# A change to a kernel

A Trainium2 kernel in raw Bass. Each change is traced through the code before it is run; then its result is given, and at the end why.

## The inputs

From the reference program:

~~~python
D_MODEL = 1024
BATCH = 1
SEQ = 256
DEPTH = 2
HEAD_DIM = 64
ROPE_DIM = HEAD_DIM // 4
ROPE_THETA = 500000.0
NORM_EPS = 1e-6
Q_BLOCK = 128
D_FF = 4 * D_MODEL
A_HEADS = 8
A_NOPE = HEAD_DIM - ROPE_DIM
A_KV_RANK = 256
IDX_HEADS = 8
IDX_DIM = 64
TOPK_MAX = 256
B_HEADS = 8
C_HEADS = 16
C_KV_GROUPS = 2
C_HPG = C_HEADS // C_KV_GROUPS
CMP_LEN = 32
CMP_STRIDE = 16
CMP_HIDDEN = 2 * HEAD_DIM
SEL_LEN = 64
SEL_N_MAX = 16
WINDOW = 512
N_BRANCH = 3
FORCE_SCORE = 1e4
AB_WIDTHS = (A_HEADS * HEAD_DIM, A_KV_RANK, ROPE_DIM, IDX_HEADS * IDX_DIM, IDX_DIM, IDX_HEADS,
             B_HEADS * HEAD_DIM, B_HEADS * HEAD_DIM, B_HEADS * HEAD_DIM, B_HEADS)
AB_IN = sum(AB_WIDTHS)
C_WIDTHS = (C_HEADS * HEAD_DIM,) + (C_KV_GROUPS * HEAD_DIM,) * 6 + (C_HEADS * N_BRANCH,)
C_IN = sum(C_WIDTHS)
MIX_WIDTH_AB = (A_HEADS + B_HEADS) * HEAD_DIM
MIX_WIDTH_C = C_HEADS * HEAD_DIM
N_EVEN = (DEPTH + 1) // 2
N_ODD = DEPTH // 2
DEPTH_2 = 1
N_MIXERS = 2
EXPAND = 2
EPS = 1e-6
def setup_inputs(seed=0):
    out = dict(first_inputs(seed))
    for name, value in second_inputs(seed + 1).items():
        if name != "x":
            out[name + "_2"] = value
    return out
def setup_inputs(seed=0):
    import zlib
    import numpy as np
    out = dict(_drawn_inputs(seed))
    spreads = {}
    factors = {'a_kv_norm': 8.0,
     'a_kidx_norm': 3.246,
     'c_b_gate': 4.165,
     'c_pe_k': 21.963,
     'c_pe_v': 8.0,
     'l0_norm_g_2': 3.899,
     'l0_q_norm_g_2': 8.0,
     'l0_k_norm_g_2': 8.0,
     'l0_lam_q1_2': 8.0,
     'l0_lam_k1_2': 8.0,
     'l0_lam_q2_2': 32.544,
     'l0_lam_k2_2': 26.04,
     'l0_head_norm_g_2': 23.799}
    for name, (base, spread) in spreads.items():
        noise = np.random.default_rng([zlib.crc32(name.encode()), seed]).standard_normal(out[name].shape)
        drawn = base * np.exp(spread * noise) if base else spread * noise
        out[name] = __import__('jax').numpy.asarray(drawn.astype(out[name].dtype))
    for name, factor in factors.items():
        out[name] = (out[name] * factor).astype(out[name].dtype)
    return out
~~~

## The kernel

This version passes the check below. Parts that the changes do not touch are left out, as marked.

~~~python
from contextlib import ExitStack
import numpy as np
import concourse.bass as bass
from concourse import mybir
F32 = mybir.dt.float32
F32R = mybir.dt.float32r
ALU = mybir.AluOpType
ACT = mybir.ActivationFunctionType
AX = mybir.AxisListType
P = 128
SEQ = 256
T = SEQ // P
# ... lines 13 to 22 left out
A_HEADS = B_HEADS = IDX_HEADS = 8
# ... lines 24 to 29 left out
C_HEADS = 16
# ... lines 31 to 48 left out
RAW = 5
SPLIT = 4
LEAD = 3
# ... lines 52 to 56 left out
U_QB = U_KV + 2
U_KB = U_QB + 4
U_VB = U_KB + 4
U_ABO = U_VB + 4
U_M0 = U_ABO + 8
# ... lines 62 to 65 left out
U_CK = U_CMP + 4
U_CQ2 = U_CK + 4
U_CO = U_CQ2 + 4
U_M1 = U_CO + 8
# ... lines 70 to 74 left out
assert UPS % RAW == UPS % SPLIT == 0 and 2 * TPP == UPS and TPP * PASSES == FT - 2
# ... lines 76 to 108 left out
def constants():
# ... lines 110 to 128 left out
    for half in range(2):
        c[:, C_HALF + half] = q // HD == half
# ... lines 131 to 139 left out
        self.eng, self.sem, self.n = eng, sem, 0
# ... lines 141 to 148 left out
    i, before = step
    return at(before * per + n, i, per)
def program(nc, x, stream, consts_d, cols_d, rows_d, sel_d, out):
    with ExitStack() as ctx:
        def sb(name, shape, dt=F32):
            return ctx.enter_context(nc.sbuf_tensor(name, shape, dt))
        def sem(name):
            return ctx.enter_context(nc.semaphore(name))
        raw = sb("raw", [P, RAW, UW])
# ... lines 158 to 183 left out
        hr = sb("hr", [P, 2, SEQ])
        hq = sb("hq", [P, 2, SEQ])
        hh = sb("hh", [P, 2, SEQ], F32R)
        hl = sb("hl", [P, 2, SEQ], F32R)
        st = sb("st", [P, 160])
        mx = sb("mx", [P, 64, T])
        nb = sb("nb", [P, 64, T])
        su = sb("su", [P, 64, T])
        rs = sb("rs", [P, 64, T])
        cf = sb("cf", [P, 64, T])
        abias = sb("abias", [P, KEYS])
        work = sb("work", [P, KEYS])
        held = sb("held", [P, 1])
        eps = sb("eps", [P, 2])
        m8 = sb("m8", [P, T, 8])
        sml = sb("sml", [P, 640])
        acc = [ctx.enter_context(nc.psum_tensor(f"acc{i}", [P, 512], F32)) for i in range(4)]
        pair = [ctx.enter_context(nc.psum_tensor(f"pair{i}", [P, 512], F32)) for i in range(2)]
        ptp = ctx.enter_context(nc.psum_tensor("ptp", [P, 512], F32))
        misc = ctx.enter_context(nc.psum_tensor("misc", [P, 512], F32))
        x_in = sem("x_in")
        id_in, c_in, sel_in = sem("id_in"), sem("c_in"), sem("sel_in")
        landed = [sem(f"landed{i}") for i in range(RAW)]
        w_hi, w_lo, w_used = sem("w_hi"), sem("w_lo"), sem("w_used")
        pool_const = sem("pool_const")
        zero_set = sem("zero_set")
        h_done = sem("h_done")
        turned, hi_out, lo_out = sem("turned"), sem("hi_out"), sem("lo_out")
        sq_done, rstd_done = sem("sq_done"), sem("rstd_done")
        ev_act, ev_dve = sem("ev_act"), sem("ev_dve")
        half_summed = sem("half_summed")
        fin_squared, fin_summed = sem("fin_squared"), sem("fin_summed")
        z_turned, z_act, z_dve = sem("z_turned"), sem("z_act"), sem("z_dve")
        z_cross, z_summed, sqr_done = sem("z_cross"), sem("z_summed"), sem("sqr_done")
        hid_hi, hid_lo = sem("hid_hi"), sem("hid_lo")
        act_c, dve_c, pool_c = sem("act_c"), sem("dve_c"), sem("pool_c")
        roped = sem("roped")
        a_stat, a_rstd = sem("a_stat"), sem("a_rstd")
        c_turned, c_hi, c_lo = sem("c_turned"), sem("c_hi"), sem("c_lo")
        dve_prep, act_prep, pe_prep = sem("dve_prep"), sem("act_prep"), sem("pe_prep")
        q_hi, q_lo = sem("q_hi"), sem("q_lo")
# ... lines 225 to 273 left out
        def pe_group(pe, g, u0, n, w, k0=0, block_b=None, free=None, after=None, ready=None, close=True, late=False):
            for uu in range(n):
# ... lines 276 to 301 left out
                else:
                    for kk in range(2):
                        k = k0 + 2 * uu + kk
                        for t in range(T):
                            ts = slice(t * P, (t + 1) * P)
                            ws = slice(kk * GW, kk * GW + w)
# ... lines 308 to 313 left out
        def pe_turn_block(pe, b, src, ccs=range(4)):
            for cc in ccs:
                q = 4 * b + cc
                if q >= 2:
                    pe.wait_ge(lo_out, q - 1)
                for c in range(2):
                    for t in range(T):
                        f = (2 * cc + c) * P
# ... lines 322 to 331 left out
        def pe_scores(m, qi, ki, half, keys=None, moff=0):
            b = slice(64 * half, 64 * half + 64)
# ... lines 334 to 354 left out
        def act_split(act, u, i=None):
            act.wait_ge(landed[u % RAW], at(16 * (u // RAW + 1), i, 16 * UPS // RAW))
            if u >= SPLIT:
                act.wait_ge(w_used, at(u - SPLIT + 1, i, UPS))
            nc.scalar.activation(wh[:, u % SPLIT, :], raw[:, u % RAW, :], ACT.Copy).then_inc(w_hi, 1)
        def dve_split(dve, u, i=None):
            dve.wait_ge(w_hi, at(u + 1, i, UPS))
            nc.vector.tensor_tensor(wl[:, u % SPLIT, :], raw[:, u % RAW, :],
                                    wh[:, u % SPLIT, :].bitcast(F32), ALU.subtract).then_inc(w_lo, 1)
        def act_turn_block(act, b, gain=None, ccs=range(4), k0=0):
            for cc in ccs:
                q = 4 * b + cc
                act.wait_ge(turned, q + 1)
                dst = xh[:, k0 + 2 * cc:k0 + 2 * cc + 2, :]
# ... lines 369 to 371 left out
                else:
                    for c in range(2):
                        last = nc.scalar.activation(dst[:, c, :], src[:, c, :], ACT.Copy,
                                                    scale=col[:, gain + 2 * cc + c:gain + 2 * cc + c + 1])
                last.then_inc(hi_out, 1)
        def dve_turn_block(dve, b, gain=None, ccs=range(4), k0=0):
            for cc in ccs:
                q = 4 * b + cc
                dve.wait_ge(hi_out, q + 1)
                dst = xl[:, k0 + 2 * cc:k0 + 2 * cc + 2, :]
                hi = xh[:, k0 + 2 * cc:k0 + 2 * cc + 2, :].bitcast(F32)
# ... lines 383 to 385 left out
                else:
                    for c in range(2):
                        last = nc.vector.scalar_tensor_tensor(
                            out=dst[:, c, :], in0=src[:, c, :],
                            scalar=col[:, gain + 2 * cc + c:gain + 2 * cc + c + 1],
# ... lines 391 to 516 left out
        STEPS_AB = A_HEADS // 2 + B_HEADS // 2
        FOX = B_HEADS // 2
        STEPS_C = C_HEADS
# ... lines 520 to 524 left out
        def own(g):
            return slice(64 * g, 64 * g + 64), slice(64 - 64 * g, 128 - 64 * g)
        def c_q_half(z, g, rows):
            return c_q(4 * z, 4)[rows, g::2, :]
        def c_q_bank(z):
            return (pair[Z_C % 2], pair[(Z_C + 1) % 2], acc[3], acc[3])[z]
        KC_AT, VC_AT = 320, 352
        def cmp_bank(half):
            return acc[2 + half][:, :].rearrange("p (t h a n) -> p t h a n", t=T, h=HPG, a=2)
        FLOOR = -1e20
        def ab_bank(st, a, t):
            t_, k0, n = TK[t]
            return (pair, acc)[a][st % 2][:, k0:k0 + n]
        def c_bank(st, t):
            return (pair, acc)[t][st % 2][:, 0:2 * (t + 1) * P]
        def c_pt(st, a):
            return (pt, pt2)[st % 2][:, a, :]
        def c_mix(st):
            return hr[:, st % 2, :].rearrange("p (a t d) -> p a t d", a=2, t=T)
        def c_stat(tile, st):
            return tile[:, 2 * st:2 * st + 2, :]
        WAKE = 11
# ... lines 547 to 556 stand in the diff
            nc.sync.dma_start(row[:, :], rows_d).then_inc(c_in, 16)
            with sp.Fori(0, UNITS // RAW - 1) as lap:
                for r in range(RAW):
                    sp.wait_ge(w_lo, lap * RAW + (r + 1))
                    load(r, lap * RAW + (r + RAW))
            for u in range(UNITS // RAW * RAW, UNITS):
                sp.wait_ge(w_lo, u - RAW + 1)
                load(u % RAW, u)
            for i, (half, t, c0, n) in enumerate(LAST_PIECES):
                sp.wait_ge(h_done, H_END - 3 + i)
                nc.sync.dma_start(out[t][:, c0:c0 + n], h[:, t, c0:c0 + n]).then_inc(stored, 16)
            sp.wait_ge(stored, 16 * len(LAST_PIECES))
        @block.tensor
        def _(pe):
            mm = nc.tensor.matmul
            def blocks(z0, blks, js, ready):
                for j in js:
                    ready(j)
# ... lines 575 to 586 left out
            def turn_h(b, h0, cc):
                pe.wait_ge(h_done, h0 + 2 * (cc // 2) + 2)
                pe_turn_block(pe, b, h, (cc,))
            def mlp(f0, u0, b, h0, next_b, next_h0):
                def up(f, u, i=None, blocks_k=range(KD)):
# ... lines 592 to 595 left out
                    for k in blocks_k:
                        if f == 0 and k % 2 == 0:
                            pe.wait_ge(lo_out, 4 * b + k // 2 + 1)
                        ks = slice(k * P, (k + 1) * P)
# ... lines 600 to 607 left out
                def down_part(f, u, half, tiles=range(T), opens=False):
                    ws = slice(half * 512, (half + 1) * 512)
                    for t in tiles:
                        ts = slice(t * P, (t + 1) * P)
                        last = mm3(acc[2 * half + t][:, :], hh[:, f % 2, ts], hl[:, f % 2, ts],
# ... lines 613 to 629 left out
                    up(f + 2, u0 + 2 + 2 * f)
                    down(f, u0 + 3 + 2 * f)
                with pe.Fori(0, PASSES - 1) as i:
                    for f in range(TPP, 2 * TPP):
                        up(f + 2, u0 + 2 + 2 * f, i)
                        down(f, u0 + 3 + 2 * f, i)
                u = u0 + 2 * FT - 2
                down_ready(FT - 2, u)
                down_part(FT - 2, u, 0)
                down_ready(FT - 1, u + 1)
                down_part(FT - 1, u + 1, 0).then_inc(half_summed, 1)
                down_part(FT - 2, u, 1).then_inc(w_used, 1)
                down_part(FT - 1, u + 1, 1, (0,))
                turn_h(next_b, next_h0, 0)
                down_part(FT - 1, u + 1, 1, (1,)).then_inc(w_used, 1)
                turn_h(next_b, next_h0, 1)
            def turn_rest(b, h0, uu):
                if uu < 2:
# ... lines 648 to 656 stand in the diff
                        last = nc.tensor.transpose(opening[cc][:, c * SEQ + t * P:c * SEQ + (t + 1) * P],
                                                   h[:, t, f:f + P], ident)
                last.then_inc(turned, 1)
            def turn_latent():
                pe.wait_ge(ev_act, 1)
                pe.wait_ge(ev_dve, 1)
                for c in range(2):
                    for t in range(T):
                        f = ACKV + c * P
                        last = nc.tensor.transpose(ptp[:, c * SEQ + t * P:c * SEQ + (t + 1) * P],
                                                   Y[:, t, f:f + P], ident)
                last.then_inc(c_turned, 1)
            def forget_sums():
                pe.wait_ge(dve_prep, 2)
                pe.wait_ge(pool_const, 1)
                pe.wait_ge(c_in, 32)
                mm(misc[0:8, 256:384], lsg[:, 0, :], tri, start=True, stop=True, skip_group_check=True)
# ... lines 674 to 679 left out
            def idx_scores(y):
                for t, k0, nk in TK:
                    for a, bank in enumerate((pair[y % 2], (misc, ptp)[y % 2])):
                        rows = slice(a * HD, (a + 1) * HD)
# ... lines 684 to 701 left out
            def ab_scores(st):
# ... lines 703 to 710 left out
                for t in range(T):
                    for a in range(2):
                        rows = slice(a * HD, (a + 1) * HD)
# ... lines 714 to 722 left out
            def ab_iter(it):
                if 0 <= it - DEEP < STEPS_AB:
                    turn_p(it - DEEP, 0)
                if it < STEPS_AB:
                    ab_scores(it)
                if it >= STEPS_AB:
                    mix(it - DEEP - 1, ab_values(it - DEEP - 1))
                if 0 <= it - DEEP < STEPS_AB:
                    turn_p(it - DEEP, 1)
                if DEEP < it < STEPS_AB:
# ... lines 733 to 736 left out
            def between(u):
# ... lines 738 to 760 left out
                if u == U_KB:
# ... lines 762 to 765 left out
                if u == U_KB + 2:
# ... lines 767 to 770 left out
                if u == U_KB + 3:
# ... lines 772 to 777 left out
                if u == U_VB:
# ... lines 779 to 784 left out
                if u == U_VB + 2:
# ... lines 786 to 792 left out
                if u == U_VB + 3:
# ... lines 794 to 799 left out
            for g, u0 in ((G_QB, U_QB), (G_KB, U_KB), (G_VB, U_VB)):
                pe_group(pe, g, u0, 4, GW, after=lambda uu, u0=u0: between(u0 + uu))
            for it in range(2, STEPS_AB + DEEP):
                ab_iter(it)
                if it in (STEPS_AB, STEPS_AB + 1):
                    pe_turn_block(pe, 1, o_tok, (it - STEPS_AB,))
            def ab_output(uu):
                if uu == 0:
                    mix(STEPS_AB - 1, ab_values(STEPS_AB - 1))
                    pe_turn_block(pe, 1, o_tok, (2,))
                if uu == 1:
                    pe.wait_ge(s_scaled, STEPS_AB)
                    pe_turn_block(pe, 1, o_tok, (3,))
            output_and_turn(G_ABO, U_ABO, 1, 0, ab_output)
# ... lines 814 to 829 left out
            for k in range(4):
# ... lines 831 to 833 left out
                for j in range(8):
                    ws = slice(j * P, (j + 1) * P)
                    c0 = (kv * NJ + uu * 8 + j) * CG * N_CMP
                    cs = slice(c0, c0 + CG * N_CMP)
# ... lines 838 to 843 left out
            def compressed(uu):
# ... lines 845 to 851 left out
                if uu == 2:
                    pe.wait_ge(dve_prep, 9)
                    for g in range(CG):
                        gs = slice(g * N_CMP, (g + 1) * N_CMP)
# ... lines 856 to 861 left out
            def c_scores(n):
                st = STEPS_AB + n
# ... lines 864 to 884 left out
            def c_iter(it):
                if 0 <= it - DEEP < STEPS_C:
                    turn_p(STEPS_AB + it - DEEP, 0)
                if it < STEPS_C:
# ... lines 889 to 891 left out
                if it >= STEPS_C:
                    mix(STEPS_AB + it - DEEP - 1, c_values(it - DEEP - 1))
                if 0 <= it - DEEP < STEPS_C:
                    turn_p(STEPS_AB + it - DEEP, 1)
                if DEEP < it < STEPS_C:
                    mix(STEPS_AB + it - DEEP - 1, c_values(it - DEEP - 1))
# ... lines 898 to 918 left out
                if it in (12, 14):
                    half = (14 - it) // 2
                    if half == 1:
# ... lines 922 to 924 left out
                    for t in range(T):
                        k = 2 * t + half
                        for r in range(2):
                            rows, cs = slice(64 * r, 64 * r + 64), slice(SEQ * r, SEQ * r + SEQ)
# ... lines 929 to 942 left out
            pe_group(pe, G_C + 3, U_CQ2, 4, GW, after=first_steps)
            for it in range(2, STEPS_C + DEEP):
                c_iter(it)
                if it == STEPS_C:
                    pe.wait_ge(dve_prep, 14)
                if it in (STEPS_C, STEPS_C + 1):
                    cc = it - STEPS_C
                    pe.wait_ge(c_added, 4 * cc + 4)
                    pe_turn_block(pe, 4, o_tok, (cc,))
            def c_output(uu):
                if uu == 0:
                    c_iter(STEPS_C + DEEP)
                    pe.wait_ge(c_added, 12)
                    pe_turn_block(pe, 4, o_tok, (2,))
                if uu == 1:
                    pe.wait_ge(c_added, STEPS_C)
                    pe_turn_block(pe, 4, o_tok, (3,))
            output_and_turn(G_CO, U_CO, 4, H_M0, c_output)
# ... lines 961 to 1062 left out
            def output(s):
                for half in range(2):
                    def free(half=half):
                        pe.wait_ge(ev_act, E0 + 4 * (s + 1) + half + 3)
                        pe.wait_ge(ev_dve, E0 + 4 * (s + 1) + half + 3)
                    pe_group(pe, half, l_unit(s + 1) + 16 + 2 * half, 2, GW, k0=o_block(s, 0), free=free,
                             ready=lambda uu: pe.wait_ge(l_o_lo, HPS * s + 2 * uu + 2), close=s + 1 < FAST,
                             after=lambda uu, half=half: behind(s + 1, 16 + 2 * half + uu))
            def last_output(hd, half):
                u = U_LAST + hd
                if half == 0:
                    pe.wait_ge(w_lo, u + 1)
                    pe.wait_ge(l_o_lo, HPS * FAST + hd + 1)
                k, ws = o_block(FAST, hd), slice(half * GW, (half + 1) * GW)
                for t in range(T):
                    ts = slice(t * P, (t + 1) * P)
                    last = mm3(acc[2 * half + t][:, :], xh[:, k, ts], xl[:, k, ts], wh[:, u % SPLIT, ws],
                               wl[:, u % SPLIT, ws], False, hd == HPS - 1)
                    if hd == HPS - 1:
                        last.then_inc(l_half, 1)
                if hd < HPS - 1 and half == 1:
                    last.then_inc(w_used, 1)
            project(0)
            for s in range(1, STEPS):
                project(s)
                output(s - 1)
            last_output(0, 0)
            last_output(0, 1)
            l_mix(FAST, 3)
            l_turn_output(FAST, 2)
            last_output(1, 0)
            last_output(1, 1)
            l_turn_output(FAST, 3)
            last_output(2, 0)
            last_output(2, 1)
            last_output(3, 0)
            last_output(3, 1)
# ... lines 1100 to 1106 stand in the diff
                act_split(act, u, i)
            def group(g, u0, n, dst, scale, w, view=None, i=None):
                for uu in range(n):
                    split(u0 + uu + LEAD, i)
                evac(act, g, u0 + n, 0, dst, scale, w, i, view)
            def p_first(st):
                act.wait_ge(s_turned, 2 * st + 1)
                if st >= 2:
                    act.wait_ge(s_mixed, st - 1)
                s_.activation(c_pt(st, 0), ptp[:, 0:KEYS], ACT.Copy).then_inc(s_copied, 1)
            def exponentials(st):
                nbs, sus = c_stat(nb, st), c_stat(su, st)
                pb = probs[:, st % DEEP, :]
                for first in range(2):
                    act.wait_ge(s_peaked, 2 * st + first + 1)
                    for second in range(2):
                        t, a = (second, first) if st < STEPS_AB else (first, second)
                        n = (t + 1) * P
                        c0 = t * 2 * P + a * n
                        last = s_.activation(pb[:, c0:c0 + n], pb[:, c0:c0 + n], ACT.Exp, scale=-1.0,
# ... lines 1127 to 1137 left out
            def mlp(f0, u0, n, next_b, next_gain):
                def cross(f, u_end, i=None):
# ... lines 1140 to 1142 left out
                    s_.activation(probs[:, f % 2, 0:SEQ], (ptp, misc)[f % 2][:, SEQ:2 * SEQ],
                                  ACT.Copy).then_inc(z_cross, 1)
                def high(f, u_free, i=None):
                    act.wait_ge(sqr_done, at(f0 + f + 1, i, TPP))
                    act.wait_ge(w_used, at(u_free, i, UPS))
                    s_.activation(hh[:, f % 2, :], hq[:, f % 2, :], ACT.Copy).then_inc(hid_hi, 1)
# ... lines 1149 to 1158 left out
                        high(f + 1, u, i)
                        cross(f + 2, u + 1, i)
                        split(u + 1 + LEAD, i)
                u = u0 + 2 * FT - 2
                high(FT - 1, u)
                split(u + LEAD)
                act_turn_block(act, next_b, next_gain, (0, 1))
                split(u + 1 + LEAD)
            act.wait_ge(pool_const, 1)
            s_.activation(held[:, :], mone[:, 0:1], ACT.Copy)
            for cc in range(4):
                if cc < LEAD:
                    split(cc)
                act.wait_ge(id_in, 32)
                act.wait_ge(turned, cc + 1)
                for c in range(2):
                    k = 2 * cc + c
# ... lines 1176 to 1182 stand in the diff
                for a, bank in enumerate((pair[y % 2], (misc, ptp)[y % 2])):
                    act.wait_ge(idx_scored, 2 * y + a + 1)
                    last = s_.activation(probs[:, y % 2, a * KEYS:(a + 1) * KEYS], bank[:, 0:KEYS], ACT.Relu)
                last.then_inc(idx_relu, 1)
            def turned_out(z, dst, scale=1.0):
                act.wait_ge(z_turned, z + 1)
                s_.activation(dst.rearrange("p c s -> p (c s)"), AB_Z[z][0][:, 0:dst.shape[1] * SEQ], ACT.Copy,
                              scale=scale).then_inc(z_act, 1)
            def keys_out(z, dst):
# ... lines 1192 to 1198 stand in the diff
                    act.wait_ge(rstd_done, 1)
                    evac(act, G_AB, U_QI, 0, Y[:, 0, 0:AQI], rr(N_A0), AQI)
                    act.wait_ge(ev_act, 1)
                    act.wait_ge(ev_dve, 1)
                    for t in range(T):
                        s_.activation(hr[:, t, 0:KV_RANK], Y[:, t, ACKV:ACKV + KV_RANK], ACT.Square,
                                      accum_out=ss(S_CKV)[:, t:t + 1])
                    for t in range(T):
                        last = s_.activation(work[:, t * HD:(t + 1) * HD], Y[:, t, AKI:AKI + HD], ACT.Square,
                                             accum_out=ss(S_KI)[:, t:t + 1])
                    last.then_inc(a_stat, 1)
                if u == U_QI + 1:
                    act.wait_ge(dve_prep, 1)
                    s_.activation(fe, fe, ACT.Exp, scale=-1.0).then_inc(act_c, 1)
                    act.wait_ge(act_c, 1)
                    s_.activation(fe, fe, ACT.Ln, bias=1.0).then_inc(act_prep, 1)
                if u == U_QI + 2:
                    act.wait_ge(c_turned, 1)
                    for c in range(2):
                        last = s_.activation(xh[:, KD + c, :], ptp[:, c * SEQ:(c + 1) * SEQ], ACT.Copy,
# ... lines 1219 to 1231 left out
                if u == U_QB:
                    evac(act, G_KV + 1, U_QB, 0, va[:, 0, :], rr(S_CKV), 512)
                if U_QB <= u < U_QB + 4:
                    relu(u - U_QB)
                if u == U_KB:
                    evac(act, G_QB, U_KB, 0, Y[:, 0, BQ:BQ + GW], rr(N_A0), GW)
                if u == U_KB + 1:
                    turned_out(3, QK[:, B_QA:B_QA + 2, :], SCALE)
                if u == U_KB + 3:
                    keys_out(5, QK[:, B_KA:B_KA + 2, :])
                if u == U_VB:
                    evac(act, G_KB, U_VB, 0, Y[:, 0, BK:BK + GW], rr(N_A0), GW)
                    turned_out(7, QK[:, B_QB:B_QB + 2, :], SCALE)
                if u == U_VB + 1:
                    keys_out(9, QK[:, B_KB:B_KB + 2, :])
            for it in range(1, STEPS_AB + DEEP):
                if 0 <= it - DEEP < STEPS_AB:
# ... lines 1249 to 1254 stand in the diff
                    evac(act, G_VB, U_ABO, 0, Y[:, 0, BV:BV + GW], rr(N_A0), GW)
            act.sem_inc(z_act, 2)
            output_and_turn(U_ABO, 2, G_MLP0)
            mlp(0, U_M0, N_M0, 3, G_ATTN1)
            act.wait_ge(h_done, H_M0)
            for t in range(T):
                last = s_.activation(o_tok[:, t, :], h[:, t, :], ACT.Square, accum_out=ss(N_A1)[:, t:t + 1])
                if t == 0:
                    for uu in range(2):
                        act_turn_block(act, 3, G_ATTN1, (2 + uu,))
                        split(U_C + uu + LEAD)
            last.then_inc(sq_done, 1)
            act.wait_ge(lam_done, 1)
            s_.activation(sml[:, 300:302], sml[:, 300:302], ACT.Exp).then_inc(lam_done, 1)
            for uu in range(2, 4):
                split(U_C + uu + LEAD)
            act.wait_ge(rstd_done, 3)
# ... lines 1272 to 1274 left out
            s_.activation(gate, gate, ACT.Tanh, scale=0.5).then_inc(act_prep, 1)
# ... lines 1276 to 1278 left out
            s_.activation(xw_h[:, :], xw[:, :], ACT.Copy).then_inc(act_prep, 1)
            split(U_CQ + 3 + LEAD)
            evac(act, G_C + 1, U_CQ + 4, 0, Y[:, 0, CQ:CQ + GW], rr(N_A1), GW)
            def q_high(z, turn):
                act.wait_ge(z_turned, turn + 1)
                for g in range(CG):
                    rows, _ = own(g)
                    src = c_q_bank(z)[rows, :].rearrange("p (c s) -> p c s", c=2)
                    s_.activation(c_q_half(z, g, rows), src, ACT.Copy, scale=SCALE).then_inc(q_hi, 1)
            for uu in range(4):
                split(U_CMP + uu + LEAD)
                if uu == 2:
                    q_high(0, Z_C)
            q_high(1, Z_C + 1)
            split(U_CK + LEAD)
            act.wait_ge(dve_mid, 2)
            s_.activation(gy, gy, ACT.Tanh, scale=0.7978845608028654).then_inc(act_prep, 1)
            for uu in range(1, 4):
                split(U_CK + uu + LEAD)
            evac(act, G_C + 2, U_CK + 4, 0, Y[:, 0, CKS:CKS + GW], rr(N_A1), GW)
            split(U_CQ2 + LEAD)
            act.wait_ge(z_turned, Z_C + 3)
            act.wait_ge(w_used, U_CMP + 4)
            for g in range(CG):
# ... lines 1303 to 1315 stand in the diff
                    evac(act, G_C + 3, U_CQ2 + 4, 0, Y[:, 0, CQ + GW:CQ + 2 * GW], rr(N_A1), GW)
                if it in (4, 6):
                    q_high(it // 2, Z_C + it // 2 + 1)
                if it == 10:
                    act.wait_ge(dve_mid, 3)
                    s_.activation(pc[:, :], pc[:, :], ACT.Exp).then_inc(act_prep, 1)
                if it == 13:
                    act.wait_ge(pe_prep, 9)
                    for r in range(2):
                        s_.activation(o_tok[:, :, 512 + SEQ * r:512 + SEQ * (r + 1)],
                                      acc[2 + r][:, :].rearrange("p (t d) -> p t d", t=T), ACT.Copy).then_inc(o_seeded, 1)
            act.sem_inc(z_act, 2)
            output_and_turn(U_CO, 5, G_MLP1)
            mlp(FT, U_M1, N_M1, 6, G_L0)
            act.wait_ge(h_done, H_M1)
            act_sumsq(act, N_F, apart=True)
            for u in range(2):
# ... lines 1333 to 1337 left out
            def l_exponentials(s, hd):
                for a in range(2):
# ... lines 1340 to 1343 left out
                    for t, k0, nk in TK:
                        last = s_.activation(prob(hd, a)[:, k0:k0 + nk], sm[:, a, k0:k0 + nk], ACT.Exp,
                                             bias=nb[:, m, t:t + 1], scale=L_SCALE, accum_out=su[:, m, t:t + 1])
                    last.then_inc(exped, 1)
            def l_squares(s, hd):
                act.wait_ge(l_pv_done, HPS * s + hd + 1)
                for t in range(T):
                    o0 = t * VDIM
                    last = s_.activation(hr[:, hd % 2, o0:o0 + VDIM], misc[:, o0:o0 + VDIM], ACT.Square,
                                         accum_out=o_ss(hd)[:, t:t + 1])
                last.then_inc(l_o_squared, 1)
            def l_output_high(s, hd):
                act.wait_ge(l_o_turned, HPS * s + hd + 1)
                s_.activation(xh[:, o_block(s, hd), :], o_bank(s, hd), ACT.Copy, scale=gain_col).then_inc(l_o_hi, 1)
            def l_table_of(s, hd):
# ... lines 1359 to 1361 left out
                s_.activation(tab(hd), dist, ACT.Copy, scale=cst[:, c:c + 1]).then_inc(l_table, 1)
            def l_copy(s, hd):
# ... lines 1364 to 1367 left out
                s_.activation(pt[:, hd % 2, :], ptp[:, 0:KEYS], ACT.Copy).then_inc(l_w_out, 1)
# ... lines 1369 to 1389 left out
            def head_squares(s, u):
                if u in (4, 8):
# ... lines 1392 to 1394 left out
                    s_.activation(spare(j), Y[:, :, j * GW:(j + 1) * GW], ACT.Square).then_inc(l_squared, 1)
# ... lines 1396 to 1404 left out
            def project(s, u):
# ... lines 1406 to 1412 left out
                if u == 14:
                    act.wait_ge(ev_act, E0 + 4 * s + 3)
                    act.wait_ge(ev_dve, E0 + 4 * s + 3)
                    s_.activation(spare(2), Y[:, :, 2 * GW:3 * GW], ACT.Tanh, scale=0.5).then_inc(l_z_tanh, 1)
# ... lines 1417 to 1446 left out
        def _(pool):
# ... lines 1448 to 1492 left out
            for it in range(STEPS_AB):
# ... lines 1494 to 1501 left out
            for it in range(STEPS_C + 3):
# ... lines 1503 to 1506 left out
                if it < STEPS_C:
                    s_ = STEPS_AB + it
                    pc_.link(coefficients(s_))
                    g.tensor_tensor(c_stat(cf, s_), c_stat(rs, s_),
                                    gate_t[:, :, 1:3, it].rearrange("p t b -> p b t"), ALU.mult).then_inc(s_coef, 1)
                st = it - 3
                if st >= 0:
                    pool.wait_ge(s_scaled, STEPS_AB + st + 1)
# ... lines 1515 to 1532 left out
            def norm(s, j):
                heads = slice(8 * j, 8 * j + 8)
# ... lines 1535 to 1561 left out
        def _(dve):
            v_ = nc.vector
            ch = Chain(dve, dve_c)
            def split(u, i=None):
                dve_split(dve, u, i)
# ... lines 1567 to 1570 left out
            def residual_group(g, u0, n, half, i=None, ahead=True, scale=None):
# ... lines 1572 to 1575 left out
                for t in range(T):
                    hs = h[:, t, half * 512:(half + 1) * 512]
                    if scale is None:
                        v_.tensor_tensor(hs, acc[2 * (g % 2) + t][:, :], hs, ALU.add).then_inc(h_done, 1)
                    else:
                        v_.scalar_tensor_tensor(out=hs, in0=hs, scalar=scale[:, t:t + 1], in1=acc[2 * (g % 2) + t][:, :],
# ... lines 1582 to 1587 left out
            def peaks(st):
                dve.wait_ge(s_turned, 2 * (st - DEEP + 1))
                for t in range(T):
                    dve.wait_ge(s_scored, 2 * st + t + 1)
                    n = (t + 1) * P
                    for a in range(2):
                        last = masked_peak(st, a, t, c_bank(st, t)[:, a * n:(a + 1) * n], caus)
                    last.then_inc(s_peaked, 1)
            def ab_peaks(st):
                if st >= DEEP:
                    dve.wait_ge(s_turned, 2 * (st - DEEP + 1))
                if st == FOX:
                    dve.wait_ge(picked_set, 1)
                for a in range(2):
                    dve.wait_ge(s_scored, 2 * st + a + 1)
                    for t in range(T):
                        last = masked_peak(st, a, t, ab_bank(st, a, t), caus if st < FOX else picked)
                    last.then_inc(s_peaked, 1)
# ... lines 1606 to 1630 left out
            def mlp(f0, u0, next_b, next_gain):
# ... lines 1632 to 1662 left out
                for half in range(2):
                    if half == 0:
# ... lines 1665 to 1667 left out
                    for t in range(T):
                        hs = h[:, t, half * 512:(half + 1) * 512]
                        v_.scalar_tensor_tensor(out=hs, in0=acc[2 * half + t][:, :], scalar=r2[:, t:t + 1],
                                                in1=hs, op0=ALU.mult, op1=ALU.add).then_inc(h_done, 1)
                    dve_turn_block(dve, next_b, next_gain, (half,))
# ... lines 1673 to 1676 left out
            for cc in range(4):
                if cc == 2:
                    dve.wait_ge(w_lo, 2)
                if cc in (0, 2):
                    split(cc)
                dve.wait_ge(hi_out, cc + 1)
                for c in range(2):
                    k = 2 * cc + c
                    last = v_.scalar_tensor_tensor(out=xl[:, k, :], in0=opening[cc][:, c * SEQ:(c + 1) * SEQ],
# ... lines 1686 to 1698 left out
                                                       scalar=wix[:, t, hd:hd + 1],
                                                       in1=(work if hd else caus)[:, k0:k0 + nk],
                                                       op0=ALU.mult, op1=ALU.add)
                    last.then_inc(idx_sums_done, 1)
                dve.wait_ge(idx_sums_done, 2 * y + 2)
                dve.sem_inc(idx_sum, 1)
            def top8():
                ch.link(*[v_.max(m8[:, t, :], work[:, k0:k0 + nk]) for t, k0, nk in TK])
                ch.link(*[v_.match_replace(work[:, k0:k0 + nk], m8[:, t, :], work[:, k0:k0 + nk], PICKED)
                          for t, k0, nk in TK])
            def turned_out(z, dst, scale=None):
                dve.wait_ge(z_turned, z + 1)
                d = dst.rearrange("p c s -> p (c s)")
                if scale is None:
                    v_.tensor_copy(d, AB_Z[z][0][:, :]).then_inc(z_dve, 1)
                else:
                    v_.tensor_scalar(d, AB_Z[z][0][:, :], scale, None, ALU.mult).then_inc(z_dve, 1)
# ... lines 1716 to 1726 stand in the diff
                    dve.wait_ge(c_in, 32)
                    dve.wait_ge(ev_act, 1)
                    dve.wait_ge(ev_dve, 1)
                    ch.link(v_.tensor_tensor(fl, Y[:, :, BF:BF + 8],
                                             row[:, R_BF:R_BF + 8].unsqueeze(1).broadcast_to([P, T, 8]), ALU.add))
                    v_.scalar_tensor_tensor(out=fe, in0=fl, scalar=-1.0, in1=fl, op0=ALU.mult,
                                            op1=ALU.max).then_inc(dve_prep, 1)
                    ch.link(v_.tensor_scalar(wix, Y[:, :, AWI:AWI + 8], (IDX_HEADS * HD) ** -0.5, None, ALU.mult))
                if u == U_QI + 2:
                    dve.wait_ge(act_prep, 1)
                    v_.scalar_tensor_tensor(out=lsg, in0=fl, scalar=0.0, in1=fe, op0=ALU.min,
                                            op1=ALU.subtract).then_inc(dve_prep, 1)
                if u == U_QI + 3:
                    dve.wait_ge(c_hi, 1)
                    for c in range(2):
                        last = v_.scalar_tensor_tensor(out=xl[:, KD + c, :], in0=ptp[:, c * SEQ:(c + 1) * SEQ],
                                                       scalar=col[:, G_KVN + c:G_KVN + c + 1],
# ... lines 1744 to 1771 left out
                if U_QB < u <= U_QB + 4:
                    idx_sums(u - U_QB - 1)
                if u == U_KB:
                    evac(dve, G_QB, U_KB, 1, Y[:, 1, BQ:BQ + GW], rr(N_A0), GW)
                if u == U_KB + 1:
                    turned_out(4, QK[:, B_QA + 2:B_QA + 4, :], SCALE)
                if u == U_KB + 3:
                    keys_out(6, QK[:, B_KA + 2:B_KA + 4, :])
                if u == U_VB:
                    evac(dve, G_KB, U_VB, 1, Y[:, 1, BK:BK + GW], rr(N_A0), GW)
                    turned_out(8, QK[:, B_QB + 2:B_QB + 4, :], SCALE)
                if u == U_VB + 1:
                    keys_out(10, QK[:, B_KB + 2:B_KB + 4, :])
                if u in TOP_AT:
                    top8()
            def ab_scaled(st):
                scaled(st, o_tok[:, :, 2 * HD * st:2 * HD * (st + 1)].rearrange("p t (a d) -> p a t d", a=2), rs)
# ... lines 1789 to 1805 stand in the diff
            output_and_turn(G_ABO, U_ABO, 2, G_MLP0, lambda: ab_scaled(STEPS_AB - 1))
            for k, (a, b) in enumerate(((R_Q1, R_K1), (R_Q2, R_K2))):
                last = v_.tensor_tensor_reduce(pt[:, 0, k * HD:(k + 1) * HD], row[:, a:a + HD], row[:, b:b + HD],
                                               1.0, 0.0, ALU.mult, ALU.add, sml[:, 300 + k:301 + k])
            last.then_inc(lam_done, 1)
            mlp(0, U_M0, 3, G_ATTN1)
            for uu in range(2):
                dve_turn_block(dve, 3, G_ATTN1, (2 + uu,))
                split(U_C + uu + LEAD)
            dve.wait_ge(lam_done, 2)
            ch.link(v_.tensor_tensor(sml[:, 302:303], sml[:, 301:302], sml[:, 300:301], ALU.subtract))
            ch.link(v_.tensor_scalar(neg_lam, sml[:, 302:303], -LAM_0, None, ALU.add))
            ch.link(v_.tensor_scalar(gain_col, gain_col, 0.5 * (1.0 - LAM_0) * VDIM ** 0.5, None, ALU.mult))
            def q_low(z, turn, seen):
                dve.wait_ge(z_turned, turn + 1)
                for g in range(CG):
                    rows, other = own(g)
                    dve.wait_ge(q_hi, seen + g + 1)
# ... lines 1824 to 1843 left out
            for kv, bank in enumerate((ptp, misc)):
                for g in range(CG):
                    rows = slice(64 * g, 64 * g + 64)
# ... lines 1847 to 1892 left out
            kc = misc[:, KC_AT:KC_AT + CG * NC].rearrange("p (g n) -> p g n", g=CG)[:, :, 0:N_CMP]
            ch.link(v_.tensor_copy(kcs[:, :, 0, 0:N_CMP], kc))
            v_.tensor_tensor(kcs[:, :, 1, 0:N_CMP], kc, kcs[:, :, 0, 0:N_CMP].bitcast(F32), ALU.subtract)
            v_.tensor_tensor(vcb.rearrange("p (i d) -> p i d", i=HPG),
                             misc[:, VC_AT:VC_AT + HD].unsqueeze(1).broadcast_to([P, HPG, HD]),
                             cst[:, C_BM:C_BM + HPG].unsqueeze(2).broadcast_to([P, HPG, HD]),
                             ALU.mult).then_inc(dve_prep, 1)
            evac(dve, G_C + 2, U_CK + 4, 1, Y[:, 1, CKS:CKS + GW], rr(N_A1), GW)
            dve.wait_ge(ev_act, left(G_C + 3))
            dve.wait_ge(ev_dve, left(G_C + 3))
            rope(v_, ch, heads_of(Y[:, :, CKS:CKS + 2 * P], 4), 4, tmp, k_roped)
            split(U_CQ2 + LEAD)
            q_low(1, Z_C + 1, 2)
            dve.wait_ge(z_turned, Z_C + 3)
            for g in range(CG):
                natural = own(g)[0]
                dve.wait_ge(q_hi, 4 + 2 * g + 2)
                src = c_q_bank(0)[natural, :].rearrange("p (c s) -> p c s", c=2)
# ... lines 1911 to 1918 stand in the diff
            cm3 = cmx.rearrange("p (t h) -> p t h", t=T)
            over_keys = cmx.unsqueeze(2).broadcast_to([P, T * NH, NC])
            def c_scaled(st):
                if st >= 2:
                    dve.wait_ge(c_added, st - 1)
                scaled(STEPS_AB + st, c_mix(st), cf)
# ... lines 1925 to 1934 stand in the diff
                    evac(dve, G_C + 3, U_CQ2 + 4, 1, Y[:, 1, CQ + GW:CQ + 2 * GW], rr(N_A1), GW)
                if it in (4, 6):
                    q_low(it // 2, Z_C + it // 2 + 1, 4 + it)
                if it in (7, 9):
                    b = it // 9
                    dve.wait_ge(cmp_scored, b + 1)
                    parts = acc[2 + b][:, :].rearrange("p (t h a n) -> p t h n a", t=T, h=HPG, a=2)
                    for t in range(T):
                        v_.tensor_reduce(pc5[:, t, b], parts[:, t], AX.X, ALU.add).then_inc(parts_added, 1)
                if it == 9:
                    dve.wait_ge(parts_added, 2 * T)
                    ch.link(v_.tensor_reduce(cmx, pcall, AX.X, ALU.max))
                    ch.link(v_.tensor_scalar(cmx, cmx, FLOOR, None, ALU.max))
                    v_.tensor_tensor(pcall, pcall, over_keys, ALU.subtract).then_inc(dve_mid, 1)
                if it == 10:
                    dve.wait_ge(act_prep, 5)
                    ch.link(v_.tensor_reduce(cmx, pcall, AX.X, ALU.add))
# ... lines 1952 to 1967 left out
            output_and_turn(G_CO, U_CO, 5, G_MLP1, lambda: c_scaled(STEPS_C - 1))
# ... lines 1969 to 1995 left out
            def l_combine(s, hd):
# ... lines 1997 to 2005 left out
                for t, k0, nk in TK:
                    ks = slice(k0, k0 + nk)
# ... lines 2008 to 2123 left out
            for half, t, c0, n in LAST_PIECES:
                dve.wait_ge(l_half, 2 * half + t + 1)
                a0 = c0 - half * 512
                v_.tensor_tensor(h[:, t, c0:c0 + n], acc[2 * half + t][:, a0:a0 + n], h[:, t, c0:c0 + n],
# ... lines 2128 to 2196 left out
~~~

## The check

Each version is built for the chip and then run in the instruction-level simulator with its race detector on. The run must end, and the outputs must be finite and agree with the reference within bounds. A version can fail by a data race, a semaphore race, a deadlock, NaN or inf, wrong values, a read of memory that it has not written, or a refusal by the build. The simulator fills memory that was never written with NaN and refuses most reads of bytes that still belong to an earlier tile.

## Change 1, to the kernel above

~~~diff
--- before.py
+++ after.py
@@ -547,10 +547,14 @@
         opening = (pair[0], pair[1], ptp, misc)
         @block.sync
         def _(sp):
-            nc.sync.dma_start(h[:, 0, :], x[0]).then_inc(x_in, 16)
             def load(r, u):
                 nc.sync.dma_start(raw[:, r, :], stream[u]).then_inc(landed[r], 16)
-            for r in range(RAW):
+            for half in range(2):
+                for t in range(T):
+                    hs = slice(half * 512, (half + 1) * 512)
+                    nc.sync.dma_start(h[:, t, hs], x[t][:, hs]).then_inc(x_in, 16)
+                load(half, half)
+            for r in range(2, RAW):
                 load(r, r)
             nc.sync.dma_start(cst[:, P:], consts_d[:, P:]).then_inc(c_in, 16)
             nc.sync.dma_start(sel_stage, sel_d).then_inc(sel_in, 16)
@@ -648,9 +652,9 @@
                     turn_h(b, h0, 2 + uu)
             pe.wait_ge(zero_set, 1)
             keep_clock(acc[3], WAKE)
-            pe.wait_ge(x_in, 32)
             pe.wait_ge(id_in, 32)
             for cc in range(4):
+                pe.wait_ge(x_in, 32 * (cc // 2) + 32)
                 for c in range(2):
                     for t in range(T):
                         f = (2 * cc + c) * P
@@ -1100,7 +1104,6 @@
         @block.scalar
         def _(act):
             s_ = nc.scalar
-            s_.dma_start(h[:, 1, :], x[1]).then_inc(x_in, 16)
             s_.dma_start(ident, consts_d[:, 0:P]).then_inc(id_in, 16)
             s_.dma_start(col[:, :], cols_d).then_inc(id_in, 16)
             def split(u, i=None):
@@ -1176,7 +1179,7 @@
                     last = s_.activation(xh[:, k, :], opening[cc][:, c * SEQ:(c + 1) * SEQ], ACT.Copy,
                                          scale=col[:, G_ATTN0 + k:G_ATTN0 + k + 1])
                 last.then_inc(hi_out, 1)
-            act.wait_ge(x_in, 32)
+            act.wait_ge(x_in, 64)
             def relu(y):
                 if y >= 2:
                     act.wait_ge(idx_sum, y - 1)
@@ -1192,7 +1195,8 @@
                 act.wait_ge(z_turned, z + 1)
                 s_.activation(dst.rearrange("p c s -> p (c s)"), AB_Z[z][0][:, :], ACT.Copy).then_inc(k_act, 1)
             for u in range(U_ABO):
-                split(u + LEAD)
+                if u + LEAD < U_ABO:
+                    split(u + LEAD)
                 if u == 0:
                     act_sumsq(act, N_A0)
                 if u == U_QI:
@@ -1249,6 +1253,8 @@
                     p_first(it - DEEP)
                 if it - 1 < STEPS_AB:
                     exponentials(it - 1)
+                if 0 <= it - (STEPS_AB - 3) < LEAD:
+                    split(U_ABO + it - (STEPS_AB - 3))
                 if it in (STEPS_AB, STEPS_AB + 1):
                     act_turn_block(act, 1, ccs=(it - STEPS_AB,))
                 if it == 1:
@@ -1303,13 +1309,13 @@
                 src = c_q_bank(0)[own(g)[0], :].rearrange("p (c s) -> p c s", c=2)
                 for rows in own(g):
                     s_.activation(c_keys(g, 0)[rows, :, :], src, ACT.Copy).then_inc(q_hi, 1)
-            for uu in range(1, 4):
-                split(U_CQ2 + uu + LEAD)
             for it in range(1, STEPS_C + DEEP):
                 if 0 <= it - DEEP < STEPS_C:
                     p_first(STEPS_AB + it - DEEP)
                 if it - 1 < STEPS_C:
                     exponentials(STEPS_AB + it - 1)
+                if 0 <= it - (STEPS_C - 3) < LEAD:
+                    split(U_CO + it - (STEPS_C - 3))
                 if it in (STEPS_C, STEPS_C + 1):
                     act_turn_block(act, 4, ccs=(it - STEPS_C,))
                 if it == 1:
@@ -1716,11 +1722,12 @@
             def keys_out(z, dst):
                 dve.wait_ge(z_turned, z + 1)
                 v_.tensor_copy(dst.rearrange("p c s -> p (c s)"), AB_Z[z][0][:, :]).then_inc(k_dve, 1)
-            TOP_AT = (U_KB + 1, U_KB + 2, U_KB + 3, U_VB, U_VB + 1, U_VB + 2)
+            TOP_AT = (U_KB + 1, U_KB + 2, U_KB + 3, U_VB, U_VB + 1, U_VB + 2, U_VB + 3)
             for u in range(U_ABO):
                 if u == U_KV:
                     evac(dve, G_QA, U_KV, 1, Y[:, 1, AQ:AQ + GW], rr(N_A0), GW)
-                split(u + LEAD)
+                if u + LEAD < U_ABO:
+                    split(u + LEAD)
                 if u == U_QI:
                     dve.wait_ge(rstd_done, 1)
                     evac(dve, G_AB, U_QI, 1, Y[:, 1, 0:AQI], rr(N_A0), AQI)
@@ -1789,17 +1796,21 @@
             for it in range(STEPS_AB + DEEP):
                 if 0 <= it - DEEP < STEPS_AB:
                     p_second(it - DEEP)
-                if it < STEPS_AB:
+                if it < STEPS_AB - 1:
                     ab_peaks(it)
                 if it > DEEP:
                     ab_scaled(it - DEEP - 1)
+                if it == STEPS_AB - 1:
+                    ab_peaks(it)
+                if 0 <= it - (STEPS_AB - 2) < LEAD:
+                    split(U_ABO + it - (STEPS_AB - 2))
                 if it in (STEPS_AB, STEPS_AB + 1):
                     dve_turn_block(dve, 1, ccs=(it - STEPS_AB,))
-                if it < 2:
+                if it == 0:
                     top8()
                 if it == 0:
                     evac(dve, G_VB, U_ABO, 1, Y[:, 1, BV:BV + GW], rr(N_A0), GW)
-                if it == 2:
+                if it == 1:
                     ch.link(v_.tensor_scalar(abias[:, :], work[:, :], PICKED / 2, NEG, ALU.is_gt, ALU.mult))
                     v_.tensor_tensor(picked[:, :], abias[:, :], caus, ALU.add).then_inc(picked_set, 1)
             dve.sem_inc(z_dve, 2)
@@ -1911,8 +1922,6 @@
                 for rows in own(g):
                     v_.tensor_tensor(c_keys(g, 1)[rows, :, :], src, c_keys(g, 0)[natural, :, :].bitcast(F32),
                                      ALU.subtract).then_inc(q_lo, 1)
-            for uu in range(1, 4):
-                split(U_CQ2 + uu + LEAD)
             NH = C_HEADS
             pcall = pc[:, :].rearrange("p (h n) -> p h n", n=NC)
             pc5 = pc[:, :].rearrange("p (t b h n) -> p t b h n", t=T, b=2, n=NC)
@@ -1925,10 +1934,14 @@
             for it in range(STEPS_C + DEEP):
                 if 0 <= it - DEEP < STEPS_C:
                     p_second(STEPS_AB + it - DEEP)
-                if it < STEPS_C:
+                if it < STEPS_C - 1:
                     peaks(STEPS_AB + it)
                 if it > DEEP:
                     c_scaled(it - DEEP - 1)
+                if it == STEPS_C - 1:
+                    peaks(STEPS_AB + it)
+                if 0 <= it - (STEPS_C - 2) < LEAD:
+                    split(U_CO + it - (STEPS_C - 2))
                 if it in (STEPS_C, STEPS_C + 1):
                     dve_turn_block(dve, 4, ccs=(it - STEPS_C,))
                 if it == 1:
~~~

### Trace

1. The hunks, in order.
   - sync: `h` arrives as four DMAs (half 0 t 0, half 0 t 1, half 1 t 0, half 1 t 1), each +16 on `x_in`; `load(0,0)` and `load(1,1)` go between and after them.
   - tensor opening: the single `x_in` 32 wait becomes 32 for cc 0, 1 and 64 for cc 2, 3.
   - scalar: its DMA of `h[:, 1, :]` is removed, and the later wait becomes 64.
   - scalar main loop and AB loop: the splits of U_ABO..U_ABO+2 move to it 5, 6, 7.
   - scalar C: the splits of U_CQ2+4..+6 move to it 13, 14, 15.
   - vector main loop: `TOP_AT` gains U_VB+3, and the last three splits leave.
   - vector AB loop: the splits go to it 6, 7, 8; `ab_peaks(7)` goes after `ab_scaled`; `top8` runs at it 0 only; `picked` is built at it 1.
   - vector C: the splits go to it 14, 15, 16, and `peaks` of the last step follows `c_scaled`.

2. Coverage of `h`. `hs` is 0:512 and then 512:1024, for t 0 and 1, so all 2 x 1024 columns are written once. Source and destination slices are both [128, 512]. Every raw slot is still loaded once: 0 and 1 in the new loop, 2 to 4 in the next. `landed[r]` gets 16 for each first lap. No unwritten bytes result.

3. Is the tensor wait for the first half exact? For cc = 0, `f = (2 * cc + c) * P` reads columns 0:256 of both t. The wait is `pe.wait_ge(x_in, 32)`. Four DMAs increment `x_in`, for a total of 64, and the sync engine issues all four with no wait among them. Before the change exactly two DMAs fed the semaphore, so 32 meant everything had landed.

4. Can 32 come from other increments than the first two DMAs'? The Trainium skill's DMA page says each participating SDMA engine adds its own +1 after its own data, that completion is not FIFO per issuing engine, and that two in-flight DMAs sharing a semaphore let a wait pass before the earlier one has landed. A 128-partition transfer uses 16 engines. One legal schedule: fifteen engines finish DMA 0 and DMA 1 (30), and one of them finishes DMA 2 (31) and DMA 3 (32). The last engine has finished nothing, yet the count is 32. Its eight partitions of `h[:, 0, 0:512]` and `h[:, 1, 0:512]` are then still in flight while `nc.tensor.transpose(opening[cc]..., h[:, t, f:f + P], ident)` reads them.

5. Does a neighbouring wait close that? Before it stand `zero_set` 1 and `id_in` 32. `id_in` belongs to the `ident` and `col` DMAs on the scalar queue, and `zero_set` concerns another buffer. `landed[0]` is issued between the halves, but it is neither awaited by sync nor a guard on DMA 2. No printed line orders the increments of half 1 after the wait for 32, so the 32 wait can be met by different sets of increments.

6. The waits of 64 are different: 64 is the total of all four DMAs, so cc 2 and 3 and `act_sumsq(act, N_A0)` are exact. The other printed DMA counters (`id_in` 32 from two, `c_in` 32 from two, `stored` for all pieces) also wait for totals, and each `landed[r]` is reissued only after `w_lo` shows the preceding load was consumed. None of these lends cover to a partial count.

7. Do the moved AB splits keep every unit once? The opening splits 0, 1, 2; the main loop covers 3..U_ABO-1. Scalar it 5, 6, 7 gives U_ABO+0, 1, 2, and vector it 6, 7, 8 gives the same. `output_and_turn` starts afterwards as before. For C, `U_CO = U_CQ2 + 4`, so the removed `U_CQ2 + uu + LEAD` for uu 1..3 is U_CO..U_CO+2, which is what it 13..15 and 14..16 supply. Counts agree.

8. Could a moved split deadlock? Scalar `split(U_ABO)` waits `w_used` U_ABO-3, and the tensor engine spends the U_VB units before its loop starts at it 2. Its raw slot needs `w_lo` U_ABO-4, already given by the main loop. Vector at it 6 waits `w_hi` U_ABO+1, raised by scalar after `exponentials(4)`, which needs `s_peaked` from vector it 4. The chain runs backward in time, so it ends. In C, vector it 14 needs scalar it 13, after `exponentials(12)`, again earlier.

9. Does `ab_scaled` before `ab_peaks(7)` wait on something needing those peaks? If DEEP is 2 (its line is left out), `ab_scaled(4)` waits for the mix of step 4, which tensor issues at it 7 after scores 7 and `turn_p(5, 1)`. Scores 7 reuse the banks of step 5, whose peaks are done, and `p_second(5)` is already issued at vector it 7. Scalar's `exponentials(4)` is likewise complete. The same shape holds for C step 15, with `c_scaled(12)` asking `c_added` 11, which pool raises from earlier scalings. No cycle appears in the printed lines.

10. The top-k count: formerly 6 + 2 = 8 rounds; now 7 + 1 = 8. The round at U_VB+3 follows the last `idx_sums` at U_QB+4. `top8` is chained, and `picked` at it 1 follows the round at it 0; `picked_set` is awaited at st 4. Where `picked` is stored is left out, so whether one step earlier meets another reader cannot be judged here.

11. Weighing. The schedule moves balance in number and close in order. The fault met first is in the opening: `x_in` is shared by four unordered DMAs and awaited at a partial count of 32. It stands on every build of this version, as a wait that different increments can satisfy; the premature read of `h` is its consequence. The forecast is a semaphore race at that wait. What remains doubtful is whether the detector treats DMAs of one queue as ordered.

Verdict before the run: it fails with a semaphore race (chance of passing: 21 in 100).

### Result

The version failed with a semaphore race.

~~~text
SemaphoreRace: PE (I-148) waits for semaphore $100 x_in >= 32, which can be met by SP (I-52) (incremented it to 16), SP (I-53) (incremented it to 32) and also by SP (I-55) (incremented it to 48), SP (I-56) (incremented it to 64): on hardware the wait may pass after either.
~~~

## Trying a fix

Step 4 found this fault. I-52 and I-53 are the half 0 DMAs, I-55 and I-56 the half 1 DMAs; all raise `x_in`, awaited by PE at 32. Half 1 needs its own semaphore, so each wait is for a total and the split arrival stays.

~~~diff
--- before.py
+++ after.py
@@ -203,4 +203,5 @@
         misc = ctx.enter_context(nc.psum_tensor("misc", [P, 512], F32))
         x_in = sem("x_in")
+        x_rest = sem("x_rest")
         id_in, c_in, sel_in = sem("id_in"), sem("c_in"), sem("sel_in")
         landed = [sem(f"landed{i}") for i in range(RAW)]
@@ -553,5 +554,5 @@
                 for t in range(T):
                     hs = slice(half * 512, (half + 1) * 512)
-                    nc.sync.dma_start(h[:, t, hs], x[t][:, hs]).then_inc(x_in, 16)
+                    nc.sync.dma_start(h[:, t, hs], x[t][:, hs]).then_inc((x_in, x_rest)[half], 16)
                 load(half, half)
             for r in range(2, RAW):
@@ -655,5 +656,5 @@
             pe.wait_ge(id_in, 32)
             for cc in range(4):
-                pe.wait_ge(x_in, 32 * (cc // 2) + 32)
+                pe.wait_ge((x_in, x_rest)[cc // 2], 32)
                 for c in range(2):
                     for t in range(T):
@@ -1180,5 +1181,6 @@
                                          scale=col[:, G_ATTN0 + k:G_ATTN0 + k + 1])
                 last.then_inc(hi_out, 1)
-            act.wait_ge(x_in, 64)
+            act.wait_ge(x_in, 32)
+            act.wait_ge(x_rest, 32)
             def relu(y):
                 if y >= 2:
~~~

Each semaphore now has exactly two DMAs and a total of 32, so neither wait can be met by the other half. Tensor blocks 0 and 1 read only columns 0:512, blocks 2 and 3 only the rest, and scalar waits for both before the squares. The new risks are one more semaphore, a left-out use of `x_in`, and a fault the first one hid in the moved peaks, splits or earlier `picked`; the counts of these agree, so passing is likely. Chance of passing: 80 in 100.

The patched version passed the check.

The run confirms that one semaphore per half, each awaited at its full 32, removes the race; the patched version was not run on a chip. The patch cures the fault and gives up neither the split arrival nor any moved line, at the price of one more semaphore. The scalar waits for `x_in` and `x_rest` are redundant but harmless: `act.wait_ge(turned, cc + 1)`, which reaches 4 before them, already covers both halves. The forecast's left-out use of `x_in` was a guess.

## Why change 1 failed

The deciding rule comes from the message and from the Trainium skill's DMA page. DMAs of one queue do not complete in order, and each of up to 16 engines posts its own +1, so among the counts of one semaphore only the total of all the DMAs in flight on it shows that a given one of them has landed. Before the change, two DMAs fed `x_in` and every printed wait asked for their total.

A chip could be harmed too: stale `h` could reach the transposes (not run).

The trace in hindsight. Steps 3 to 5 decided it, and step 6 rightly clears the waits for totals.

Step 9 rested on a guess, "If DEEP is 2". Step 7's "The opening splits 0, 1, 2" holds for scalar. Vector's printed opening splits only 0 and 2, and unit 1's low part is in left-out lines.

Step 11's doubt, whether the detector treats DMAs of one queue as ordered, is settled for the increments of `x_in` here: it does not. The patched version keeps the moved splits, the moved peaks, the 7 + 1 `top8` rounds and the earlier `picked`, so the doubts of steps 9 and 10 are settled, for the simulator only.

To carry over. When a load is cut into more DMAs on one semaphore so that a consumer can start early, check that every wait asks for the total of all DMAs that may be in flight on it. To wait for a part, give each part a semaphore of its own, or issue the later DMAs only after that wait or after the counted DMAs have landed.
